# Two-layer token mixer with product-key expert feed-forward, sparse and dense

A Trainium2 kernel in Tile, and a series of changes to it. Each change is traced through the code, then its result is given.

Each of two layers mixes a 512-token group and a 128-token group, then routes every token through product keys and adds a weighted sum of expert rows. `sparse_peer` serves 128 tokens at a time: indirect DMAs from `nc.gpsimd` fetch rows into the "g" slots, the vector engine takes dot products, and it (in `weighted`) or the tensor engine (in `multiplied`) forms the sums. `dense_peer` serves the other 384 tokens by running all 128 expert blocks on the tensor engine and multiplying by gates that are read back from DRAM. `found` builds those gates with one-hot matmuls and stores them in `gd`; in layer 1 the first tile's gates are instead scattered with accumulation into the zeroed `gz`, one head's 16 scatters per batch, with a fence between batches. Python generators interleave the streams; their order comes from tracked reads and writes, from the slots of shared tags, and from manual edges such as `after`, `follow` and `behind`.

## The inputs

The reference program's inputs, by name, type and shape:

~~~text
x_prompt: float32 [1, 512, 1024]
x_sample: float32 [8, 16, 1024]
cache_conv: float32 [1, 8, 2, 512]
cache_k: float32 [1, 8, 128, 2, 64]
cache_v: float32 [1, 8, 128, 2, 64]
state_hgrn: float32 [1, 8, 8, 128, 128]
norm_mix: float32 [2, 1024]
norm_ffn: float32 [2, 1024]
even_w_in: float32 [1, 1024, 2304]
even_conv_w: float32 [1, 3, 512]
even_q_gain: float32 [1, 64]
even_k_gain: float32 [1, 64]
even_sinks: float32 [1, 8]
even_w_out: float32 [1, 1024, 1024]
hgrn_w_in: float32 [1, 1024, 4096]
hgrn_lb: float32 [2, 1024]
hgrn_out_gain: float32 [1, 1024]
hgrn_w_out: float32 [1, 1024, 1024]
peer_w_query: float32 [2, 1024, 2048]
peer_sub_keys: float32 [2, 8, 2, 128, 128]
peer_u: float32 [2, 16384, 1024]
peer_v: float32 [2, 16384, 1024]
~~~

## The kernel

This version passes the check below. Parts that the changes do not touch are left out, as marked.

~~~python
from contextlib import ExitStack
import concourse.bass as bass
import concourse.tile as tile
from concourse import mybir
from concourse._compat import with_exitstack
from concourse.masks import make_identity
F32 = mybir.dt.float32
F32R = mybir.dt.float32r
I32 = mybir.dt.int32
U32 = mybir.dt.uint32
U16 = mybir.dt.uint16
AF = mybir.ActivationFunctionType
OP = mybir.AluOpType
AX = mybir.AxisListType
EPS = 1e-6
NEG = -1e30
LOW = -3e38
NG = 6
NZ = 3
PACE = ((4,4,4,0)*10+(4,)*90,(3,))
THR = (1, 1, 1)
GM, GR, GS = ((4,),(1,)*40+(2,)*60), (8,8), (8,8)
KT = (1, 0)
LATER = 1000
ORDER = ('SSPSPSPSPSPPPPPPPPSPSPPPSPSPSPSS','SPPP'*50)
K0, SN = 56, (1,)
PS = 1000
SW2 = [('g', 'g', 'g')]
SB2 = ['s']
SW1, S1T = ('u4', 'uh', 'xa'), ('lay', 'lays', 'lay')
SHARE = (3, 3)
FR = (0, 1)
MK = 1
WB = dict(p=['y0','y1'],r=['y2','y3','s','y5'],o=['y4'])
KB = (0, 40)
LD = (1000, 0)
PO = (0, 1)
PEO = (0, 1)
LG = 4
DEEP = (54, 126)
LW = (1000, 1000)
RS = 0
SUM = dict(s=(None, "xn"), t=("vm", "vm"))
KQ = (-1, -1)
SC = (0, 1)
FE = ((12, 5, 72), (12, 10, 94))
class Group:
    def __init__(self, name, x, c0, n, tiles):
        self.name, self.x, self.c0, self.n, self.tiles = name, x, c0, n, tiles
    def xk(self, k):
        return self.x[:, k, self.c0:self.c0 + self.n]
@with_exitstack
def kernel_body(ctx: ExitStack, tc: tile.TileContext, t: dict):
    nc = tc.nc
    V, S, P, T, Y = nc.vector, nc.scalar, nc.gpsimd, nc.tensor, nc.sync
    con = ctx.enter_context(tc.tile_pool(name="con", bufs=1))
    sb = ctx.enter_context(tc.tile_pool(name="sb", bufs=1))
    ps = ctx.enter_context(tc.tile_pool(name="ps", bufs=1, space=bass.MemoryType.PSUM))
    dr = ctx.enter_context(tc.tile_pool(name="dr", bufs=1, space=bass.MemoryType.DRAM))
    BUFS = {"u4": 2, "uh": 2, "lo": 2, "v4": 4, "vh": 2, "w3": 2, "ge": 2, "g8": 2,
            "nat": 2, "g": NG, "sq": 2, "at": 2, "ai": 5, "vm": 1, "bt": 2, "bi": 2, "el": 2, "els": 2, "ln": 1,
            "gatea": 3, "mr": 1, "xa": 2, "xb": 4}
    def tl(tag, shape, dt=F32, name=None):
        return sb.tile(shape, dt, name=name or tag, tag=tag, bufs=BUFS.get(tag, 1))
    banks, turn = {}, {}
    def bank(tag):
        return ps.tile([128, 512], F32, name="p" + tag, tag=tag, bufs=1)
    def gps(who):
        turn[who] = turn.get(who, -1) + 1
        return bank(banks[who][turn[who] % len(banks[who])])
    cons = con.tile([128, 78], F32, name="cons")
# ... lines 72 to 77 left out
    xs = con.tile([128, 8, 128], F32, name="xs")
    Y.dma_start(xs, t["xT"][:, :, 512:640])
    xp = con.tile([128, 8, 512], F32, name="xp")
    Y.dma_start(xp, t["xT"][:, :, 0:512])
    GP = Group("p", xp, 0, 512, [(128 * i, "p", i) for i in range(4)])
    GS_ = Group("s", xs, 0, 128, [(0, "s", 0)])
    GT = Group("t", xp, 0, 128, [(0, "p", 0)])
    GA = Group("a", xp, 128, 384, [(128 * i, "p", i + 1) for i in range(3)])
    ident = con.tile([128, 128], F32, name="ident")
    make_identity(nc, ident)
    identr = con.tile([128, 128], F32R, name="identr")
    V.tensor_copy(identr, ident)
    ones = con.tile([128, 128], F32, name="ones")
    V.memset(ones, 1.0)
    ones2 = con.tile([128, 128], F32, name="ones2")
# ... lines 93 to 95 left out
    iota = con.tile([128, 128], F32, name="iota")
    P.iota(iota, pattern=[[1, 128]], base=0, channel_multiplier=0, allow_small_or_imprecise_dtypes=True)
    iota16 = iota[:, 0:16]
    qgain8 = con.tile([128, 1], F32, name="qgain8")
    V.tensor_scalar(qgain8, cons[:, 44:45], 0.125, None, op0=OP.mult)
    kgain = cons[:, 45:46]
    blk = con.tile([128, 128], F32, name="blk")
    P.memset(blk, 1.0)
    bview = blk.rearrange("p (b i) -> p b i", i=16)
    P.affine_select(bview, bview, pattern=[[-16, 8], [0, 16]], compare_op=OP.is_ge, fill=0.0,
                    base=0, channel_multiplier=1)
    P.affine_select(bview, bview, pattern=[[16, 8], [0, 16]], compare_op=OP.is_ge, fill=0.0,
                    base=15, channel_multiplier=-1)
    trib = con.tile([128, 128], F32, name="trib")
    P.affine_select(trib, blk, pattern=[[1, 128]], compare_op=OP.is_ge, fill=0.0,
                    base=0, channel_multiplier=-1)
    pblk = con.tile([128, 8], F32, name="pblk")
    V.tensor_reduce(pblk, bview, axis=AX.X, op=OP.add)
    V.tensor_scalar(pblk, pblk, 1.0 / 16, None, op0=OP.mult)
    par = con.tile([128, 2], F32, name="par")
    V.tensor_reduce(par, pblk.rearrange("p (g e) -> p e g", e=2), axis=AX.X, op=OP.add)
    scanm = con.tile([128, 512], F32, name="scanm")
    V.memset(scanm, 1.0)
    V.memset(scanm[:, 0:512:16], 0.0)
    lbt = con.tile([128, 6, 8], F32, name="lbt")
# ... lines 121 to 126 left out
    V.tensor_tensor(lbt[:, 1], lbt[:, 1], lbt[:, 3], op=OP.mult)
    V.tensor_tensor(lbt[:, 2], lbt[:, 2], lbt[:, 3], op=OP.mult)
    V.tensor_tensor(lbt[:, 4], lbt[:, 1], lbt[:, 2], op=OP.add)
    V.tensor_tensor(lbt[:, 4], lbt[:, 4], lbt[:, 1], op=OP.subtract)
    V.tensor_scalar(lbt[:, 5], lbt[:, 4], -1.0, 1.0, op0=OP.mult, op1=OP.add)
    lb, oml = lbt[:, 4], lbt[:, 5]
    place = con.tile([128, 2], F32, name="place")
    P.iota(place[:, 0:1], pattern=[[1, 1]], base=0, channel_multiplier=1, allow_small_or_imprecise_dtypes=True)
    for g in range(3):
        V.tensor_scalar(place[:, 1:2], place[:, 0:1], g * (32.0 * 128 * 128) + 32, 32.0 * 128 * 128 - 32,
                        op0=OP.is_ge, op1=OP.mult)
        V.tensor_tensor(place[:, 0:1], place[:, 0:1], place[:, 1:2], op=OP.add)
    gz = dr.tile([4, 128, 128, 32], F32, name="gz", tag="gz", bufs=1)
    zero = con.tile([128, 128], F32, name="zero")
    stone = con.tile([1, 1], F32, name="stone")
    fills = []
    def cleared():
        while mark[0] is None:
            yield 1
        after(V.memset(zero, 0.0))
        flat = gz.rearrange("g p k t -> (g p k t)").rearrange("(p r c) -> p r c", p=128, c=128)
        for i in range(0, 128, 32):
            fills.append(Y.dma_start(flat[:, i:i + 32], zero[:, None].to_broadcast([128, 32, 128])))
            for _ in range(6):
                yield 1
    def behind(ins, others):
        for d in others:
            tc.add_manual_dep(ins.ins, d.ins.name, mybir.DependencyInfo(
                mybir.DependencyClass.Sync, mybir.DependencyReason.DATA), reason="gates in DRAM")
    zring = []
    for i in range(NZ):
        z = con.tile([128, 2, 63], F32, name=f"zr{i}")
        V.memset(z, 0.0)
        zring.append(z)
    lay = tl("lay", [128, 1536])
    lays = tl("lays", [128, 512])
    kTz = {"p": [lay[:, 512 * g:512 * g + 512] for g in range(2)], "s": [lays[:, 128 * g:128 * g + 128] for g in range(2)]}
    vnat = {"p": lay[:, 1024:1536].rearrange("p (s d) -> p s d", s=4), "s": lays[:, None, 256:384]}
    mask_s = lays[:, 384:512]
    for z in kTz.values():
# ... lines 167 to 172 left out
    def follow(ins, m):
        tc.add_manual_dep(ins.ins, m.ins.name, mybir.DependencyInfo(
            mybir.DependencyClass.NoSync, mybir.DependencyReason.SCHED_ONLY), reason="order")
    tg = {"s": dict(w=[('g', 'uh', 'lo')], sq="g", r="g", v="g", a="g", x="g"),
          "p": dict(w=("u4", "uh", "lo"), sq="sq", r="pa", v="pb", a="w3", x="ge")}
    def small(tag, n, name=None):
        return tl(tag, [128, 512 if n > 128 or tag != "idf" else 128], name=name)[:, :n]
    def rsqrt(who, src, n, inv, out):
        vn = small(tg[who]["v"], n, "rs_v")
# ... lines 182 to 192 left out
    def split(hi, lo, src):
        S.activation(hi, src, AF.Copy)
        return V.tensor_tensor(lo, src, hi.bitcast(F32), op=OP.subtract)
    def xhl_tile(G):
        if G is GP:
            w = [tl(tag, [128, 2, 512], F32R, name="xhl") for tag in ("xa", "xa", "xb", "xb", "xb", "xb", "xc", "xd")]
            return lambda v, k: w[k][:, v]
        w = [tl("nat", [128, 8, 128], F32R, name=f"xhl{v}") for v in range(2)]
        return lambda v, k: w[v][:, k]
# ... lines 202 to 217 left out
    def halves(tags, shape, src):
        raw = tl(tags[0], shape, name="wraw")
        Y.dma_start(raw, src)
        hi = tl(tags[1], shape, F32R, name="whi")
        lo = tl(tags[2], shape, F32R, name="wlo")
        d = split(hi, lo, raw)
        if tags[0] == "u4":
            mark[0] = d
        marks.append(d)
        return hi, lo
    def product2(p, w, xhl, first=None):
        for xv, wv in ((0, 0), (1, 0), (0, 1)):
            for k in range(8):
                m = T.matmul(p, w[wv][:, k], xhl(xv, k), start=(k == 0 and xv == wv), stop=(k == 7 and wv == 1))
                if first is not None:
                    follow(m, first)
                    first = None
    def product(p, w, xhl):
        for k in range(8):
            T.matmul(p, w[0][:, k], xhl(0, k), start=(k == 0), stop=False)
            T.matmul(p, w[0][:, k], xhl(1, k), start=False, stop=False)
            T.matmul(p, w[1][:, k], xhl(0, k), start=False, stop=(k == 7))
    def linear(xhl, src):
        w = halves(("u4", "uh", "lo"), [128, 8, 128], src)
        p = gps("p")
        product(p, w, xhl)
        return p
# ... lines 245 to 259 left out
    def turned(rows, nb):
        q = gps("s").rearrange("p (b c) -> p b c", b=4)
        for b in range(nb):
            T.transpose(q[:, b], rows[:, 128 * b:128 * b + 128], ident)
        return q
    def split_mix(hl, mix, ks):
        for k in ks:
            split(hl(0, k), hl(1, k), mix(k))
# ... lines 268 to 287 left out
    def qk_norm(who, raw, n):
        sq = small(tg[who]["sq"], n, "qsq")
        S.activation(sq, raw, AF.Square)
        q2 = gps(who)[:, :n]
        T.matmul(q2, ones2, sq, start=True, stop=True)
        r = small(tg[who]["r"], n, "qr")
        rsqrt(who, q2, n, 1.0 / 64, r)
        return r
    def put_keys(who, raw, r, n):
        for g in range(2):
            pr = slice(64 * g, 64 * g + 64)
            V.scalar_tensor_tensor(kTz[who][g][pr], raw[pr], kgain[pr], r[pr], op0=OP.mult, op1=OP.mult)
    def conv(o, u, c):
        V.tensor_scalar(o, u[0], convw[:, 0, c:c + 1], None, op0=OP.mult)
        for j in (1, 2):
            V.scalar_tensor_tensor(o, u[j], convw[:, j, c:c + 1], o, op0=OP.mult, op1=OP.add)
# ... lines 304 to 512 left out
    def hgrn(G, gs):
# ... lines 514 to 527 left out
        def lins(u):
# ... lines 529 to 543 left out
            yield (kt, kd, qt, vi, el)
        def gate(u):
            p = lin(3, u)
            S.activation(gs[:, u] if isp else gs[:, 4 * u:4 * u + 4].rearrange("p h t -> p (h t)"), p, AF.Silu)
            yield 1
        who = "r" if isp else "s"
        t4 = lambda a: a.rearrange("p (j c) -> p j c", j=4)
        def turn4(out, src):
            p = gps(who)
            for j in range(4):
                T.transpose(p[:, 128 * j:128 * j + 128], src[:, 128 * j:128 * j + 128], ident)
            S.activation(out, p, AF.Copy)
        def masked(vi):
            vm = tl("vm", [128, 4, 2, 128])
            for e in range(2):
                S.activation(vm[:, :, e], t4(vi), AF.Copy, scale=par[:, e:e + 1])
            return vm
        def update(j, cur, nxt, kd, vm, el):
            for r in range(4):
                kv = gps(who)
                rows = slice(32 * r, 32 * r + 32)
                T.matmul(kv[:, 0:256], kd[rows, 128 * j:128 * j + 128], vm[rows, j].rearrange("p e c -> p (e c)"),
                         start=True, stop=True, tile_position=(32 * r, 0))
                for b in range(2 * r, 2 * r + 2):
                    d = V.scalar_tensor_tensor(nxt(b), cur(b), el[:, 8 * j + b:8 * j + b + 1],
                                               kv[:, 128 * (b % 2):128 * (b % 2) + 128], op0=OP.mult, op1=OP.add)
            mark[0] = d if MK else mark[0]
# ... lines 571 to 675 left out
        yield from out_proj(G, hl, t["wo1"], r)
    def best(sv, si, w):
        V.max(out=sv[:, 0:8], in_=w)
        V.max_index(out=si[:, 0:8], in_max=sv[:, 0:8], in_values=w)
        m = tl("mr", [128, 128])[:, :w.shape[-1]]
        V.match_replace(out=m, in_to_replace=sv[:, 0:8], in_values=w, imm_value=LOW)
        V.max(out=sv[:, 8:16], in_=m)
        V.max_index(out=si[:, 8:16], in_max=sv[:, 8:16], in_values=m)
    def route_p(l, xhl, sv, si):
        for hp in range(16):
            if hp % 8 == 0:
                kt = tl("v4", [128, 8, 128], name="keys")
                Y.dma_start(kt, t["keys"][l, :, hp:hp + 8])
            q = small("ge", 512, "qq")
            S.activation(q, linear(xhl, t["wq"][l, hp]), AF.Copy)
            s = gps("p")
            for a in range(4):
                T.matmul(s[:, 128 * a:128 * a + 128], q[:, 128 * a:128 * a + 128], kt[:, hp % 8], start=True, stop=True)
            for a in range(4):
                best(sv[:, a, hp], si[:, a, hp], s[:, 128 * a:128 * a + 128])
            yield 1
    def route_s(l, xhl, sv, si, kt_tag):
        for m in range(4):
            if m % 2 == 0:
# ... lines 700 to 709 left out
            yield 1
    def select(name, sv, si, quad):
        cv = tl("cv", [128, 8, 16])
        ci = tl("ci", [128, 8, 16], U32)
        kf = tl("pb", [128, 2, 8, 16], name="kf")
        s5 = sv.rearrange("p (h s) k -> p h s k", s=2)
        i5 = si.rearrange("p (h s) k -> p h s k", s=2)
        cand = tl(quad, [128, 8, 112], name="cand")
        V.tensor_tensor(cand[:, :, 0:64].rearrange("p h (i j) -> p h i j", i=4),
                        s5[:, :, 0, 0:4, None].to_broadcast([128, 8, 4, 16]),
                        s5[:, :, 1, None, :].to_broadcast([128, 8, 4, 16]), op=OP.add)
        V.tensor_tensor(cand[:, :, 64:112].rearrange("p h (i j) -> p h i j", i=12),
                        s5[:, :, 0, 4:16, None].to_broadcast([128, 8, 12, 4]),
                        s5[:, :, 1, None, 0:4].to_broadcast([128, 8, 12, 4]), op=OP.add)
        for g in range(8):
            best(cv[:, g], ci[:, g], cand[:, g])
        cf = ci.rearrange("p h k -> p (h k)")
        iu = tl("pa", [128, 3, 128], U32, name="iu")
        V.tensor_scalar(iu[:, 0], cf, 4, None, op0=OP.logical_shift_right)
        V.tensor_scalar(iu[:, 1], cf, 2, None, op0=OP.logical_shift_right)
        V.scalar_tensor_tensor(iu[:, 0], iu[:, 1], 12.0, iu[:, 0], op0=OP.subtract, op1=OP.max)
        V.tensor_scalar(iu[:, 1], cf, 3, None, op0=OP.bitwise_and)
        V.tensor_scalar(iu[:, 2], cf, 12, None, op0=OP.bitwise_and)
        V.scalar_tensor_tensor(iu[:, 2], cf, 64.0, iu[:, 2], op0=OP.is_lt, op1=OP.mult)
        V.tensor_tensor(iu[:, 1], iu[:, 1], iu[:, 2], op=OP.add)
        for side in range(2):
            for hh in range(2):
                hs = slice(4 * hh, 4 * hh + 4)
                oh = tl(quad, [128, 64, 16], name="oh")
                V.tensor_tensor(oh, iu[:, side, 64 * hh:64 * hh + 64, None].to_broadcast([128, 64, 16]),
                                iota16[:, None, :].to_broadcast([128, 64, 16]), op=OP.is_equal)
                o4 = oh.rearrange("p (h k) i -> p h k i", h=4)
                V.tensor_tensor(o4, o4, i5[:, hs, side, None, :].to_broadcast([128, 4, 16, 16]), op=OP.mult)
                V.tensor_reduce(kf[:, side, hs].rearrange("p h k -> p (h k)"), oh, axis=AX.X, op=OP.add)
        gate = tl("gate" + name, [128, 8, 16])
        V.tensor_tensor(gate, cv, cv[:, :, 0:1].to_broadcast([128, 8, 16]), op=OP.subtract)
        S.activation(gate, gate, AF.Exp)
        gsum = tl("gsum", [128, 8])
        V.tensor_reduce(gsum, gate, axis=AX.X, op=OP.add)
        V.reciprocal(gsum, gsum)
        V.tensor_tensor(gate, gate, gsum[:, :, None].to_broadcast([128, 8, 16]), op=OP.mult)
        k2 = kf.rearrange("p s h k -> p s (h k)")
        return k2[:, 0], k2[:, 1], gate.rearrange("p h k -> p (h k)")
    def sparse_peer(G, l, xhl, sv, si, quad, acc=None):
        who = G.name
        xn = tl("xn", [128, 1024], name="xnn")
        for hf in range(2):
            p = gps(who)
            for u in range(4):
                for v in range(2):
                    T.matmul(p[:, 128 * u:128 * u + 128], xhl(v, 4 * hf + u), identr, start=(v == 0), stop=(v == 1))
            S.activation(xn[:, 512 * hf:512 * hf + 512], p, AF.Copy)
        k1, k2, gate = select(who, sv, si, quad)
        idf = tl("idf", [128, 128])
        V.scalar_tensor_tensor(idf, k1, 128.0, k2, op0=OP.mult, op1=OP.add)
        idt = None
        if acc is None:
            tp = gps(who)[:, :128]
            T.transpose(tp, idf, ident)
            idt = tl("bt", [128, 128], I32, name="idt")
            V.tensor_copy(idt, tp)
        yield 1
        idx = tl("bi", [128, 128], I32, name="idx")
        after(V.tensor_copy(idx, idf))
        w = tl("wact", [128, 128])
        rows = []
        for s in range(128 + LG):
            if s < 128:
                rows.append(tl("g", [128, 1024], name="gu"))
                P.indirect_dma_start(out=rows[s], out_offset=None, in_=t["u"][l],
                                     in_offset=bass.IndirectOffsetOnAxis(ap=idx[:, s:s + 1], axis=0))
            if s >= LG:
                g = rows[s - LG]
                d = V.tensor_tensor_reduce(out=g, in0=g, in1=xn, scale=1.0, scalar=0.0, op0=OP.mult, op1=OP.add,
                                           accum_out=w[:, s - LG:s - LG + 1])
                if paced[0] == 2:
                    after(d, 4 - s % 4)
                elif s % 4 == 0 and paced[0]:
                    after(d)
            yield 1
        S.activation(w, w, AF.Gelu)
        V.tensor_tensor(w, w, gate, op=OP.mult)
        if acc is not None:
            yield from weighted(G, l, idx, w, acc)
        else:
            yield from multiplied(G, l, idt, w)
    def put(G, l, hf, t0, n, q):
        xv = G.x[:, 4 * hf:4 * hf + 4, G.c0 + t0:G.c0 + t0 + n]
        V.tensor_tensor(xv, xv, q, op=OP.add)
        if l and t0 + n == 128:
            o0 = 512 if G is GS_ else G.c0
            Y.dma_start(t["o_y"][:, 4 * hf:4 * hf + 4, o0:o0 + 128], G.x[:, 4 * hf:4 * hf + 4, G.c0:G.c0 + 128])
    def weighted(G, l, idx, w, acc):
        y = tl(acc, [128, 1024], name="yv")
        rows = []
        for s in range(128 + LG):
            if s < 128:
                rows.append(tl("g", [128, 1024], name="gv"))
                P.indirect_dma_start(out=rows[s], out_offset=None, in_=t["v"][l],
                                     in_offset=bass.IndirectOffsetOnAxis(ap=idx[:, s:s + 1], axis=0))
            if s >= LG:
                e = s - LG
                if e == 0:
                    d = V.tensor_scalar(y, rows[e], w[:, e:e + 1], None, op0=OP.mult)
                else:
                    d = V.scalar_tensor_tensor(y, rows[e], w[:, e:e + 1], y, op0=OP.mult, op1=OP.add)
                if paced[0] == 2:
                    after(d, 4 - s % 4)
                elif s % 4 == 0 and paced[0]:
                    after(d)
            yield 1
        for hf in range(2):
            q = gps("v").rearrange("p (k q) -> p k q", k=4)
            for u in range(4):
                T.transpose(q[:, u], y[:, 512 * hf + 128 * u:512 * hf + 128 * u + 128], ident)
            put(G, l, hf, 0, 128, q)
    def multiplied(G, l, idt, w):
        tp = gps("v")[:, :128]
        T.transpose(tp, w, ident)
        wT = tl("wT", [128, 4, 32])
        S.activation(wT.rearrange("p c j -> p (c j)"), tp, AF.Copy)
        tok = [64 * rd + 32 * c + j for rd in range(2) for j in range(32) for c in range(2)]
        rows = []
        for s in range(128 + LG):
            if s < 128:
                rows.append(tl("g", [128, 1024], name="gv"))
                P.indirect_dma_start(out=rows[s], out_offset=None, in_=t["v"][l],
                                     in_offset=bass.IndirectOffsetOnAxis(ap=idt[:, tok[s]:tok[s] + 1], axis=0))
            yield 1
            if s < LG:
                continue
            i, c = tok[s - LG], (s - LG) % 2
            rd, j = i // 64, i % 32
            if c == 0:
                if j == 0:
                    y = gps("v")
                z = zring[j % NZ]
                d = V.tensor_copy(z[:, :, 31:32], wT[:, 2 * rd:2 * rd + 2, j:j + 1])
                if paced[0] == 2:
                    after(d, 4 - 2 * (j % 2))
                elif j % 2 == 0 and paced[0]:
                    after(d)
            for hf in range(2):
                q0 = 64 * hf + 32 * c
                T.matmul(y[q0:q0 + 32], z[:, c, 31 - j:63 - j], rows[s - LG][:, 512 * hf:512 * hf + 512], start=(j == 0),
                         stop=(j == 31), skip_group_check=True, tile_position=(0, q0))
            if j < 31 or c == 0:
                continue
            ys = tl("ln", [128, 512], name="ys")
            S.activation(ys, y, AF.Copy)
            q = gps("v").rearrange("p (k q) -> p k q", k=4)
            for u in range(4):
                T.transpose(q[:, u], ys[:, 128 * u:128 * u + 128], ident)
            for hf in range(2):
                put(G, l, hf, 64 * rd, 64, q[:, :, 64 * hf:64 * hf + 64])
    def dense_peer(l, xhl, sv, si):
        G = GA
        n = G.n
        FIRST, EACH, NA = FE[l]
        AHEAD = list(range(128 - NA, 128))
        nt = len(G.tiles)
        gd = dr.tile([n // 32, 128, 128, 32], F32, name="gd", tag="gd", bufs=1)
        sd = dr.tile([len(AHEAD), 128, n], F32, name="sd", tag="sd", bufs=1)
        early = iter(AHEAD)
        def ahead(m):
            for _ in range(m):
                k = next(early, None)
                if k is None:
                    return
                w = halves(("u4", "uh", "lo"), [128, 8, 128], t["uT"][l, k])
                i = AHEAD.index(k)
                s = gps("h")[:, :n]
                product(s, w, xhl)
                ge = small("ge", n)
                S.activation(ge, s, AF.Gelu)
                Y.dma_start(sd[i], ge)
        def found(a, k1, k2, gate):
            tr = []
            for v, sc in ((k1, 1.0), (k2, 1.0), (gate, 1.0), (k1, -1.0), (gate, -2.0)):
                if sc > 0:
                    tp = gps("a")[:, :128]
                    T.transpose(tp, v, ident)
                d = tl("ai", [128, 128], name="tr")
                S.activation(d, tp if sc > 0 else tr[0 if v is k1 else 2], AF.Copy, scale=sc)
                tr.append(d)
            k1T, k2T, gT, nk1, ng = tr
            if FR[l]:
                gh = tl("sq", [128, 512], F32R, name="gh")
                split(gh[:, 0:128], ng, gT)
            for q in range(4):
                st = [tl("g8", [128, 64, 32], name=f"st{i}") for i in range(2)]
                for q2 in range(4):
                    t0 = 32 * q + 8 * q2
                    oh = tl("vm" if FR[l] else "vh", [128, 8, 128], name="ohb")
                    V.tensor_tensor(oh, iota[:, None, :].to_broadcast([128, 8, 128]),
                                    k2T[:, t0:t0 + 8, None].to_broadcast([128, 8, 128]), op=OP.is_equal)
                    if FR[l]:
                        e1 = tl("nat", [128, 8, 128], F32R, name="e1")
                        V.tensor_tensor(e1, iota[:, None, :].to_broadcast([128, 8, 128]),
                                        k1T[:, t0:t0 + 8, None].to_broadcast([128, 8, 128]), op=OP.is_equal)
                        ohh = tl("vh", [128, 8, 128], F32R, name="ohh")
                        V.tensor_tensor(ohh, oh, gh[:, t0:t0 + 8, None].bitcast(F32).to_broadcast([128, 8, 128]), op=OP.mult)
                    for t4 in range(2):
                        p = gps("a").rearrange("p (t k) -> p t k", t=4)
                        ats = tl("at", [128, 4, 128], F32R if FR[l] else F32, name="oha")
                        for u in range(4):
                            tt = t0 + 4 * t4 + u
                            at = ats[:, u]
                            if FR[l]:
                                o = 4 * t4 + u
                                S.activation(at, oh[:, o], AF.Copy, scale=ng[:, tt:tt + 1])
                                T.matmul(p[:, u], ohh[:, o], e1[:, o], start=True, stop=False)
                                T.matmul(p[:, u], at, e1[:, o], start=False, stop=True)
                                continue
                            if u % SHARE[l] == SHARE[l] - 1:
                                S.activation(at, iota, AF.Abs, bias=nk1[:, tt:tt + 1])
                                S.activation(at, at, AF.Relu, bias=gT[:, tt:tt + 1], scale=ng[:, tt:tt + 1])
                            else:
                                V.tensor_scalar(at, iota, k1T[:, tt:tt + 1], gT[:, tt:tt + 1],
                                                op0=OP.is_equal, op1=OP.mult)
                            T.matmul(p[:, u], oh[:, 4 * t4 + u], at, start=True, stop=True)
                        o0 = 8 * q2 + 4 * t4
                        for i in range(2):
                            S.activation(st[i][:, :, o0:o0 + 4].rearrange("p k t -> p t k"),
                                         p[:, :, 64 * i:64 * i + 64], AF.Copy)
                for i in range(2):
                    Y.dma_start(gd[4 * a + q, :, 64 * i:64 * i + 64, :], st[i])
                yield 1
        def spread(k1, k2, gate):
            at = tl("idf", [128, 128], name="at0")
            V.scalar_tensor_tensor(at, k2, 128.0, k1, op0=OP.mult, op1=OP.add)
            V.tensor_scalar(at, at, 32.0, place[:, 0:1], op0=OP.mult, op1=OP.add)
            ati = tl("bt", [128, 128], I32, name="ati")
            V.tensor_copy(ati, at)
            flat = gz.rearrange("g p k (t o) -> (g p k t) o", o=1)
            last = fills
            for h in range(9):
                f = P.memset(stone, 0.0)
                behind(f, last)
                if fences:
                    follow(f, fences[-1])
                fences.append(f)
                last = []
                for j in range(16 * h, min(16 * h + 16, 128)):
                    d = P.indirect_dma_start(out=flat, out_offset=bass.IndirectOffsetOnAxis(ap=ati[:, j:j + 1], axis=0),
                                             in_=gate[:, j:j + 1], in_offset=None, compute_op=OP.add)
                    tc.declare_no_dep(d.ins, group="gz", reason="other elements")
                    tc.add_to_no_dep_group("gz", d.ins)
                    follow(d, f)
                    last.append(d)
        fences = []
        for _ in range(FIRST):
            ahead(1)
            yield 1
        if SC[l]:
            spread(*select("a", sv[:, 0], si[:, 0], "v4"))
        for a in range(SC[l], nt):
            for _ in found(a, *select("a", sv[:, a], si[:, a], "v4")):
                ahead(EACH)
                yield 1
        ahead(len(AHEAD))
        yp = [[bank(f"y{2 * a + hf}") for hf in range(2)] for a in range(nt)]
        gch = {}
        mult = [None, None]
        def scores(k):
# ... lines 975 to 978 left out
            else:
                w = halves(("u4", "uh", "lo"), [128, 8, 128], t["uT"][l, k])
                s = bank("b" if k < KB[l] and k % 2 else "s")[:, :n]
                product2(s, w, xhl, mult[1] if PEO[l] else None) if PO[l] else product(s, w, xhl)
                S.activation(ge, s, AF.Gelu)
            if k % 4 == 0:
                gch[k // 4] = tl("g8", [128, n // 32, 4, 32], name="gch")
                if SC[l]:
                    behind(Y.dma_start(gch[k // 4][:, 0:4], gz[:, :, k:k + 4, :].rearrange("g p k t -> p g k t")), fences[-1:])
                g0 = 4 * SC[l]
                Y.dma_start(gch[k // 4][:, g0:], gd[g0:, :, k:k + 4, :].rearrange("g p k t -> p g k t"))
            g3 = ge.rearrange("p (g t) -> p g t", t=32)
            marks.append(None)
            marks[-1] = mult[0] = V.tensor_tensor(g3, g3, gch[k // 4][:, :, k % 4], op=OP.mult)
            wt = tl(("w3", "nat")[k % 2] if deep else "w3", [128, 2, 384], F32R, name="wt")[:, :, :n]
            marks.append(split(wt[:, 0], wt[:, 1], ge))
            return wt
        def values(k):
            return halves(("v4", "vh", "lo"), [128, 1024], t["v"][l][128 * k:128 * k + 128])
        def combine(k, wt, vh):
            for wv, vv in ((0, 0), (1, 0), (0, 1)):
                for a in range(nt):
                    for hf in range(2):
                        mult[1] = T.matmul(yp[a][hf], wt[:, wv, 128 * a:128 * a + 128], vh[vv][:, 512 * hf:512 * hf + 512],
                                 start=(k == 0 and wv == 0 and vv == 0), stop=(k == 127 and vv == 1))
        todo = iter(range(128))
        wts, vhs = {}, {}
        for k in range(128):
            while len(wts) <= (2 if DEEP[l] > k + 2 else 1):
                j = next(todo, None)
                if j is None:
                    break
                wts[j] = scores(j)
                if DEEP[l] <= j + 1 and j not in vhs:
                    vhs[j] = values(j)
            for j in (k, k + 1):
                if j < 128 and j not in vhs:
                    vhs[j] = values(j)
            combine(k, wts.pop(k), vhs[k])
            mark[0] = mult[0]
            yield 1
        for a, (c0, kind, i) in enumerate(G.tiles):
            for hf in range(2):
                ys = tl("vh", [128, 512], name="ys")
                S.activation(ys, yp[a][hf], AF.Copy)
                q = bank(f"y{2 * a + hf}").rearrange("p (k q) -> p k q", k=4)
                for u in range(4):
                    T.transpose(q[:, u], ys[:, 128 * u:128 * u + 128], ident)
                xv = G.x[:, 4 * hf:4 * hf + 4, G.c0 + c0:G.c0 + c0 + 128]
                V.tensor_tensor(xv, xv, q, op=OP.add)
                if l:
                    Y.dma_start(t["o_y"][:, 4 * hf:4 * hf + 4, G.c0 + c0:G.c0 + c0 + 128], xv)
    mark, paced = [None], [False]
    def after(ins, back=0):
        m = marks[-back] if back and len(marks) >= back else mark[0]
        if m is not None:
            tc.add_manual_dep(ins.ins, m.ins.name, mybir.DependencyInfo(
                mybir.DependencyClass.NoSync, mybir.DependencyReason.SCHED_ONLY), reason="order")
    gathers, late, later = [], [], [LATER]
    def gather(n):
        for _ in range(n):
            at = tc.cur_priority
            tc.cur_priority = at + later[0]
            while gathers:
                try:
                    next(gathers[0])
                    break
                except StopIteration:
                    gathers.pop(0)
            tc.cur_priority = at
    def chain_s(l):
        if l == 0:
            yield from even_s(None)
        else:
            yield from hgrn(GS_, tl("xc", [128, 8, 128], name="gss"))
        xhl = rmsnorm(GS_, 1 + 2 * l)
        tags = S1T if l else ("g", "g", "g")
        top = tl(tags[1], [128, 384], name="tops")
        sv = top[:, 0:256].rearrange("p (h k) -> p h k", k=16)
        si = top[:, 256:384].bitcast(U16).rearrange("p (h k) -> p h k", k=16)
        yield from route_s(l, xhl, sv, si, tags[0])
        sp = sparse_peer(GS_, l, xhl, sv, si, tags[2], SUM["s"][l])
        next(sp)
        gathers.append(sp)
        yield 1
    def mixer_p(l):
        if l == 0:
            mixt = [tl("v4", [128, 2, 512], name=f"mix{i}") for i in range(4)]
            yield from even_p(mixt)
        else:
            yield from hgrn(GP, GsP([tl("v4", [128, 2, 512], name=f"gs{i}") for i in range(4)]))
    class GsP:
        def __init__(self, w):
            self.w = w
        def __getitem__(self, key):
            return self.w[key[1] // 2][:, key[1] % 2]
    banks.update({"s": ["b", "y5"], "p": ["y0", "y1", "y2", "y3", "y4", "s"], "v": ["b"], "t": ["y4"]})
    cs = chain_s(0)
    for l in range(2):
        if l:
            tg["p"].update(sq="w3", r="ge", v="ge", a="g8")
            banks.update(WB)
        order = iter(ORDER[l])
        clears = cleared() if SC[l] else iter(())
        mp = mixer_p(l)
        mk, mark[0], paced[0] = 0, None, THR[0]
        later[0] = LW[l]
        while True:
            w = next(order, "P")
            next(clears, None)
            if w == "S":
                if cs is not None:
                    next(cs, None)
                continue
            if next(mp, None) is None:
                break
            if gathers:
                gather(GM[l][mk % len(GM[l])])
                mk += 1
                if l and mk == PS:
                    banks["p"] = ["y0", "y1", "s"]
        for _ in clears:
            pass
        for _ in cs or ():
            pass
        paced[0] = False
        later[0] = LATER
        xhl = rmsnorm(GP, 1 + 2 * l)
        banks.update({"p": ["y0", "y1", "y2", "y3"], "a": ["y0", "y1", "y2", "y3"], "h": ["s", "y5"]})
        sv, si = tl("v4", [128, 4, 16, 16], name="sv"), tl("w3", [128, 4, 16, 16], U16, name="si")
        xa = lambda v, k, xhl=xhl: xhl(v, k)[:, 128:512]
        xt = lambda v, k, xhl=xhl: xhl(v, k)[:, 0:128]
        de = dense_peer(l, xa, sv[:, 1:4], si[:, 1:4])
        for i, _ in enumerate(route_p(l, xhl, sv, si)):
            if i < FE[l][0]:
                next(de)
            gather(GR[l])
        if SC[l]:
            next(de)
            gather(GS[l])
        spt = sparse_peer(GT, l, xt, sv[:, 0], si[:, 0], "v4", SUM["t"][l])
        next(spt)
        if KT[l] < 0:
            gathers.append(spt)
        for i in range(12 - 5 * SC[l]):
            next(de)
            if i == KQ[l]:
                gathers.append(spt)
            gather(GS[l])
        mark[0], paced[0] = None, THR[1 + l]
        marks.clear()
        later[0] = LD[l]
        if l == 0:
            banks.update({"s": ["s"], "u": ['b']})
            tg["s"] = dict(w=[SW1], sq="sq", r="pa", v="pb", a="idf", x="pa")
            cs = chain_s(1)
        for k, _ in enumerate(de):
            if k == KT[l]:
                gathers.append(spt)
            if l or gathers and (gathers[0] is spt or cs is not None):
                gather(PACE[l][k % len(PACE[l])])
            if l == 0 and cs is not None and k >= K0:
                if spt not in gathers:
                    tg["s"]["w"] = SW2
                    banks["s"] = SB2
                    if late and next(late[0], None) is None:
                        late.pop(0)
                for _ in range(SN[k % len(SN)]):
                    if cs is not None and next(cs, None) is None:
                        cs = None
        if l == 0:
            while late:
                for _ in late.pop(0):
                    pass
# ... lines 1153 to 1159 left out
def kernel(**inputs):
# ... lines 1161 to 1164 left out
    C = np.ascontiguousarray
    def blocks(w):
        return C(w.reshape(8, 128, -1, 128).transpose(2, 1, 0, 3))
    def col(v):
        return v.reshape(8, 128).T
# ... lines 1170 to 1176 left out
    cons = np.concatenate(
        [col(a["norm_mix"][0]), col(a["norm_ffn"][0]), col(a["norm_mix"][1]), col(a["norm_ffn"][1]),
         a["even_conv_w"][0].reshape(3, 4, 128).transpose(2, 0, 1).reshape(128, 12),
         np.tile(a["even_q_gain"][0], 2)[:, None], np.tile(a["even_k_gain"][0], 2)[:, None],
# ... lines 1181 to 1208 left out
    for k, v in ins.items():
        t[k] = nc.dram_tensor(k, v.shape, mybir.dt.from_np(v.dtype), kind="ExternalInput").ap()
    for k, s in outs.items():
        t[k] = nc.dram_tensor(k, s, F32, kind="ExternalOutput").ap()
# ... lines 1213 to 1231 left out
~~~

## The check

Each version is built for the chip and then run in the instruction-level simulator with its race detector on. The run must end, and the outputs must be finite and agree with the reference within bounds. A version can fail by a data race (a PSUM bank conflict among them), a semaphore race, a deadlock, NaN or inf, wrong values, a read of memory that it has not written, or a refusal by the build. The simulator fills memory that was never written with NaN and refuses most reads of bytes that still belong to an earlier tile. Tile gives a tile its slot at its first write; tiles of one tag take their slots in the order in which the code first writes them, while other ready work may be reordered; a deadlock over slots is found when the kernel is built.

## Change 1, to the kernel above

~~~diff
--- before.py
+++ after.py
@@ -1113,14 +1113,11 @@
             if i < FE[l][0]:
                 next(de)
             gather(GR[l])
-        if SC[l]:
-            next(de)
-            gather(GS[l])
         spt = sparse_peer(GT, l, xt, sv[:, 0], si[:, 0], "v4", SUM["t"][l])
         next(spt)
         if KT[l] < 0:
             gathers.append(spt)
-        for i in range(12 - 5 * SC[l]):
+        for i in range(12):
             next(de)
             if i == KQ[l]:
                 gathers.append(spt)
~~~

The change drops the separate `next(de)` and `gather` that preceded `sparse_peer` when `SC[l]` is set, and steps `de` twelve times afterwards in both layers. Two things are to be checked: whether the "idf" slot passes between `idf` of `spt` and `at0` of `spread` without a circular wait, and whether the `combine` passes traced before `marks.clear()` need nothing traced after it.

The tag "idf" has one slot. `next(spt)` runs `sparse_peer` to its first yield and writes `idf`; the reader `after(V.tensor_copy(idx, idf))` stands beyond that yield. `KT[1]` is 0 and `KQ[1]` is -1, so `spt` joins `gathers` only in the last loop. The next `next(de)` runs `spread`, whose `at0` is second in line for the slot.

The 12 `FIRST` yields are spent during `route_p`. Of the twelve steps after `next(spt)`, two `found` tiles take eight, so four trace `combine` for blocks 0 to 3. `mark[0]` is then cleared, and the next pass sets `mark[0] = mult[0]`, a gate multiply of `scores`, before `spt` resumes.

`after` therefore puts the copy behind that multiply. The multiply needs `gch`, whose `gz` load stands behind `fences[-1:]`. That fence stands behind scatters that read `ati`, and `ati` is copied from `at0`. `at0` waits for the "idf" slot, which only the copy frees. The circle is closed.

Verdict: it deadlocks.

Result: the version deadlocked.

~~~text
DeadlockException: Deadlock detected!
Tile at0_23693 (needed by I-23694, InstTensorScalarPtr from kernel.py::940) is waiting for a slot of tag 'idf' of pool 'sb' (bufs=1); all of that tag's slots are held by idf_23606.
Tile kf_24093 (needed by I-24156, InstTensorReduce from kernel.py::743) is waiting for a slot of tag 'pb' of pool 'sb' (bufs=1); all of that tag's slots are held by kf_23610.
Tile oh_24165 (needed by I-24166, InstTensorTensor from kernel.py::739) is waiting for a slot of tag 'v4' of pool 'sb' (bufs=4); all of that tag's slots are held by oh_24153, oh_24157, oh_24161, sv_21629.
Tile wraw_28611 (needed by I-28612, InstDMACopy from kernel.py::220) is waiting for a slot of tag 'u4' of pool 'sb' (bufs=2); all of that tag's slots are held by wraw_28486, wraw_28547.
[cut]
~~~

## Change 2, to the kernel above

~~~diff
--- before.py
+++ after.py
@@ -43,7 +43,7 @@
 SUM = dict(s=(None, "xn"), t=("vm", "vm"))
 KQ = (-1, -1)
 SC = (0, 1)
-FE = ((12, 5, 72), (12, 10, 94))
+FE = ((12, 5, 72), (12, 8, 82))
 class Group:
     def __init__(self, name, x, c0, n, tiles):
         self.name, self.x, self.c0, self.n, self.tiles = name, x, c0, n, tiles
@@ -59,7 +59,7 @@
     dr = ctx.enter_context(tc.tile_pool(name="dr", bufs=1, space=bass.MemoryType.DRAM))
     BUFS = {"u4": 2, "uh": 2, "lo": 2, "v4": 4, "vh": 2, "w3": 2, "ge": 2, "g8": 2,
             "nat": 2, "g": NG, "sq": 2, "at": 2, "ai": 5, "vm": 1, "bt": 2, "bi": 2, "el": 2, "els": 2, "ln": 1,
-            "gatea": 3, "mr": 1, "xa": 2, "xb": 4}
+            "gatea": 2, "mr": 1, "xa": 2, "xb": 4}
     def tl(tag, shape, dt=F32, name=None):
         return sb.tile(shape, dt, name=name or tag, tag=tag, bufs=BUFS.get(tag, 1))
     banks, turn = {}, {}
@@ -137,16 +137,16 @@
                         op0=OP.is_ge, op1=OP.mult)
         V.tensor_tensor(place[:, 0:1], place[:, 0:1], place[:, 1:2], op=OP.add)
     gz = dr.tile([4, 128, 128, 32], F32, name="gz", tag="gz", bufs=1)
-    zero = con.tile([128, 128], F32, name="zero")
+    zero = con.tile([128, 256], F32, name="zero")
     stone = con.tile([1, 1], F32, name="stone")
     fills = []
     def cleared():
         while mark[0] is None:
             yield 1
         after(V.memset(zero, 0.0))
-        flat = gz.rearrange("g p k t -> (g p k t)").rearrange("(p r c) -> p r c", p=128, c=128)
-        for i in range(0, 128, 32):
-            fills.append(Y.dma_start(flat[:, i:i + 32], zero[:, None].to_broadcast([128, 32, 128])))
+        flat = gz.rearrange("g p k t -> (g p k t)").rearrange("(p r c) -> p r c", p=128, c=256)
+        for i in range(0, 64, 16):
+            fills.append(Y.dma_start(flat[:, i:i + 16], zero[:, None].to_broadcast([128, 16, 256])))
             for _ in range(6):
                 yield 1
     def behind(ins, others):
@@ -936,10 +936,10 @@
                     Y.dma_start(gd[4 * a + q, :, 64 * i:64 * i + 64, :], st[i])
                 yield 1
         def spread(k1, k2, gate):
-            at = tl("idf", [128, 128], name="at0")
+            at = tl("ai", [128, 128], name="at0")
             V.scalar_tensor_tensor(at, k2, 128.0, k1, op0=OP.mult, op1=OP.add)
             V.tensor_scalar(at, at, 32.0, place[:, 0:1], op0=OP.mult, op1=OP.add)
-            ati = tl("bt", [128, 128], I32, name="ati")
+            ati = tl("ai", [128, 128], I32, name="ati")
             V.tensor_copy(ati, at)
             flat = gz.rearrange("g p k (t o) -> (g p k t) o", o=1)
             last = fills
@@ -961,9 +961,7 @@
         for _ in range(FIRST):
             ahead(1)
             yield 1
-        if SC[l]:
-            spread(*select("a", sv[:, 0], si[:, 0], "v4"))
-        for a in range(SC[l], nt):
+        for a in range(nt):
             for _ in found(a, *select("a", sv[:, a], si[:, a], "v4")):
                 ahead(EACH)
                 yield 1
@@ -1113,14 +1111,11 @@
             if i < FE[l][0]:
                 next(de)
             gather(GR[l])
-        if SC[l]:
-            next(de)
-            gather(GS[l])
         spt = sparse_peer(GT, l, xt, sv[:, 0], si[:, 0], "v4", SUM["t"][l])
         next(spt)
         if KT[l] < 0:
             gathers.append(spt)
-        for i in range(12 - 5 * SC[l]):
+        for i in range(12 - 4 * SC[l]):
             next(de)
             if i == KQ[l]:
                 gathers.append(spt)
~~~

The change sends all three tiles through `found`, drops the `spread` call, widens `zero`, and adjusts `FE`, tags, buffer counts and the stepping of `de`. Two things are to be checked: whether the four `fills` together still zero every element of `gz`, and whether what `scores` loads into `gch[k // 4][:, 0:4]` is the first tile's gates.

`gz` has 4 × 128 × 128 × 32 = 2,097,152 elements. `flat` views them as 128 partitions of 64 rows of 256, and `range(0, 64, 16)` issues four fills of 16 rows each from a `zero` that is memset over all 256 columns. Four times 16 is 64, so every element becomes zero and the first place holds.

`SC[1]` is still 1. In layer 1 `scores` therefore loads `gch[k // 4][:, 0:4]` from `gz`, and `g0 = 4 * SC[l]` makes the other load start at group 4 of `gd`. The first tile's gates now go through `found` with `a` equal to 0, which stores them in groups 0 to 3 of `gd`, outside that load. The scatters into `gz` live in `spread`, whose call is gone; `fences` is empty, so `behind` adds no edge.

The multiply by `gch` sets the first 128 of the 384 columns of `ge` to zero in every block. Tokens 128 to 255 of the 512-token group get no layer-1 expert sum, and `o_y` is wrong for them.

Verdict: it gives wrong values.

Result: the version gave wrong values.

~~~text
output 0 (1, 512, 1024): relative error 3.526e-02 (under 2e-2 is asked for); farthest at (0, 148, 81): 73.85970306396484 for 146.30227661132812
output 1 (8, 16, 1024): relative error 1.617e-05 (under 2e-2 is asked for); farthest at (3, 9, 681): 84.3141098022461 for 84.3551254272461
output 2 (1, 1, 2, 512): relative error 6.309e-07 (under 2e-2 is asked for); farthest at (0, 0, 0, 455): -39.17162322998047 for -39.171566009521484
output 3 (1, 1, 128, 2, 64): relative error 4.472e-07 (under 2e-2 is asked for); farthest at (0, 0, 73, 1, 54): 43.8978385925293 for 43.89775848388672
output 4 (1, 1, 128, 2, 64): relative error 4.383e-07 (under 2e-2 is asked for); farthest at (0, 0, 54, 1, 15): 8.318316459655762 for 8.31832504272461
[cut]
~~~

## Change 3, to the kernel above

~~~diff
--- before.py
+++ after.py
@@ -43,7 +43,7 @@
 SUM = dict(s=(None, "xn"), t=("vm", "vm"))
 KQ = (-1, -1)
 SC = (0, 1)
-FE = ((12, 5, 72), (12, 10, 94))
+FE = ((12, 5, 72), (12, 8, 82))
 class Group:
     def __init__(self, name, x, c0, n, tiles):
         self.name, self.x, self.c0, self.n, self.tiles = name, x, c0, n, tiles
@@ -59,7 +59,7 @@
     dr = ctx.enter_context(tc.tile_pool(name="dr", bufs=1, space=bass.MemoryType.DRAM))
     BUFS = {"u4": 2, "uh": 2, "lo": 2, "v4": 4, "vh": 2, "w3": 2, "ge": 2, "g8": 2,
             "nat": 2, "g": NG, "sq": 2, "at": 2, "ai": 5, "vm": 1, "bt": 2, "bi": 2, "el": 2, "els": 2, "ln": 1,
-            "gatea": 3, "mr": 1, "xa": 2, "xb": 4}
+            "gatea": 2, "mr": 1, "xa": 2, "xb": 4}
     def tl(tag, shape, dt=F32, name=None):
         return sb.tile(shape, dt, name=name or tag, tag=tag, bufs=BUFS.get(tag, 1))
     banks, turn = {}, {}
@@ -137,16 +137,14 @@
                         op0=OP.is_ge, op1=OP.mult)
         V.tensor_tensor(place[:, 0:1], place[:, 0:1], place[:, 1:2], op=OP.add)
     gz = dr.tile([4, 128, 128, 32], F32, name="gz", tag="gz", bufs=1)
-    zero = con.tile([128, 128], F32, name="zero")
+    zero = con.tile([128, 256], F32, name="zero")
+    V.memset(zero, 0.0)
     stone = con.tile([1, 1], F32, name="stone")
     fills = []
     def cleared():
-        while mark[0] is None:
-            yield 1
-        after(V.memset(zero, 0.0))
-        flat = gz.rearrange("g p k t -> (g p k t)").rearrange("(p r c) -> p r c", p=128, c=128)
-        for i in range(0, 128, 32):
-            fills.append(Y.dma_start(flat[:, i:i + 32], zero[:, None].to_broadcast([128, 32, 128])))
+        flat = gz.rearrange("g p k t -> (g p k t)").rearrange("(p r c) -> p r c", p=128, c=256)
+        for i in range(0, 64, 16):
+            fills.append(Y.dma_start(flat[:, i:i + 16], zero[:, None].to_broadcast([128, 16, 256])))
             for _ in range(6):
                 yield 1
     def behind(ins, others):
@@ -936,10 +934,10 @@
                     Y.dma_start(gd[4 * a + q, :, 64 * i:64 * i + 64, :], st[i])
                 yield 1
         def spread(k1, k2, gate):
-            at = tl("idf", [128, 128], name="at0")
+            at = tl("ai", [128, 128], name="at0")
             V.scalar_tensor_tensor(at, k2, 128.0, k1, op0=OP.mult, op1=OP.add)
             V.tensor_scalar(at, at, 32.0, place[:, 0:1], op0=OP.mult, op1=OP.add)
-            ati = tl("bt", [128, 128], I32, name="ati")
+            ati = tl("ai", [128, 128], I32, name="ati")
             V.tensor_copy(ati, at)
             flat = gz.rearrange("g p k (t o) -> (g p k t) o", o=1)
             last = fills
@@ -1113,14 +1111,11 @@
             if i < FE[l][0]:
                 next(de)
             gather(GR[l])
-        if SC[l]:
-            next(de)
-            gather(GS[l])
         spt = sparse_peer(GT, l, xt, sv[:, 0], si[:, 0], "v4", SUM["t"][l])
         next(spt)
         if KT[l] < 0:
             gathers.append(spt)
-        for i in range(12 - 5 * SC[l]):
+        for i in range(12 - 4 * SC[l]):
             next(de)
             if i == KQ[l]:
                 gathers.append(spt)
~~~

The change clears `gz` from a wider `zero` set at start, moves `at0` and `ati` to tag "ai", cuts "gatea" to two slots, and runs `spread` after `next(spt)`. Two things are to be checked: whether every scatter into `gz` comes after all of `fills`, and whether the "ai" and "gatea" slots that `spread` takes are freed without a circular wait.

`cleared` appends four fills of 16 rows × 256 columns on 128 partitions, 2,097,152 elements in all, and `for _ in clears:` exhausts it before `dense_peer` is called. In `spread`, `last = fills`, so `behind(f, last)` gives the first `P.memset(stone, 0.0)` a Sync edge from all four. `follow(d, f)` puts each scatter behind its batch's memset on the same engine, and each later memset follows `fences[-1]`. The Trainium skill's PSUM page gives GpSimd a strict FIFO queue, so no scatter passes the first memset's wait.

Tag "ai" has five slots: `at0`, `ati`, then `k1T`, `k2T` and `gT` of the next `found`. `nk1` takes the slot of `at0` after the copy into `ati`. `ng` needs one more: that of `nk1`, which has no reader in layer 1 because `FR[1]` is 1, or that of `ati` after 128 scatters, which need `fills`, `ati` and `gate`. "gatea" has two slots; the second `gate` is freed by its transpose in `found`, so the third `gate` need not wait for the one those scatters release. `spt`, paused at its first yield, keeps `idf`, `xn` and its own "gatet" tile. Neither `spread` nor its `select` takes any of these, so its chain ends at `fills` and closes no circle.

Verdict: it passes the check.

Result: the version passed the check.

## Change 4, on top of change 3

~~~diff
--- before.py
+++ after.py
@@ -133,7 +133,7 @@
     place = con.tile([128, 2], F32, name="place")
     P.iota(place[:, 0:1], pattern=[[1, 1]], base=0, channel_multiplier=1, allow_small_or_imprecise_dtypes=True)
     for g in range(3):
-        V.tensor_scalar(place[:, 1:2], place[:, 0:1], g * (32.0 * 128 * 128) + 32, 32.0 * 128 * 128 - 32,
+        V.tensor_scalar(place[:, 1:2], place[:, 0:1], g * (32.0 * 128 * 128) + 32.0 * (g + 1), 32.0 * 128 * 128 - 32,
                         op0=OP.is_ge, op1=OP.mult)
         V.tensor_tensor(place[:, 0:1], place[:, 0:1], place[:, 1:2], op=OP.add)
     gz = dr.tile([4, 128, 128, 32], F32, name="gz", tag="gz", bufs=1)
@@ -1115,7 +1115,7 @@
         next(spt)
         if KT[l] < 0:
             gathers.append(spt)
-        for i in range(12 - 4 * SC[l]):
+        for i in range(12):
             next(de)
             if i == KQ[l]:
                 gathers.append(spt)
~~~

The change rewrites the threshold in the loop that builds `place`, and steps `de` twelve times after `next(spt)` in both layers. Two things are to be checked: whether `place` gives each of the 128 tokens the offset of its own group and column in `gz`, and whether the `combine` passes traced before `spt` resumes need no slot that `spt` holds.

Let B be 32 × 128 × 128 = 524,288; `place` starts as token p. At g = 0, tokens from 32 up become B + p − 32. At g = 1 the threshold is B + 64, which only tokens from 96 up reach, so 64 to 95 stay at B + 32 to B + 63. At g = 2 no token reaches 2B + 96. Token 64 + c at `k1` thus shares an element with token 32 + c at `k1` + 1 and the same `k2`.

A batch is one head's 16 scatters, exempted by `declare_no_dep` and fenced only at its ends. Its 32 token pairs with 16 × 16 picks, over eight heads, make 65,536 pairings on 16,384 experts, four meetings on average if the picks fall evenly. One scatter then reads in `gz` what another writes, with no wait between: a data race. The skill's DMA page says that an accumulate's write that lands between another's read and write is lost on the chip.

Group 3 also gets at most some gates of the last expert, a fault that only the later comparison meets. Of the twelve steps, eight end `found` and four trace `combine`; `spt` holds `idf`, `xn` and "gatet", none of which they take.

Verdict: it fails with a data race.

Result: the version failed with a data race.

~~~text
RaceCondition: Single-core race (core 0)
READ(gz_123) without proper synchronization with prior op WRITE(gz_123) that updates DMASW2_49 to 1568, but this READ only waited on DMASW2_49 >= 1552. Both are SDMA packets (numbered per (queue, engine) ring, over the whole run, in the order their producers registered them): prior is packet #778 on SWDGE queue 0 (qPoolDynamic) engine 7; current is packet #779 on SWDGE queue 0 (qPoolDynamic) engine 15: different SDMA engines of one queue, and nothing but a waited semaphore orders packets across engines. Remedy: wait the earlier DMA's semaphore before issuing the later one, or keep every packet [cut]
[cut]
~~~

## Change 5, on top of change 3

~~~diff
--- before.py
+++ after.py
@@ -42,8 +42,7 @@
 RS = 0
 SUM = dict(s=(None, "xn"), t=("vm", "vm"))
 KQ = (-1, -1)
-SC = (0, 1)
-FE = ((12, 5, 72), (12, 8, 82))
+FE = ((12, 5, 72), (12, 5, 82))
 class Group:
     def __init__(self, name, x, c0, n, tiles):
         self.name, self.x, self.c0, self.n, self.tiles = name, x, c0, n, tiles
@@ -138,10 +137,12 @@
         V.tensor_tensor(place[:, 0:1], place[:, 0:1], place[:, 1:2], op=OP.add)
     gz = dr.tile([4, 128, 128, 32], F32, name="gz", tag="gz", bufs=1)
     zero = con.tile([128, 256], F32, name="zero")
-    V.memset(zero, 0.0)
     stone = con.tile([1, 1], F32, name="stone")
     fills = []
     def cleared():
+        while mark[0] is None:
+            yield 1
+        after(V.memset(zero, 0.0))
         flat = gz.rearrange("g p k t -> (g p k t)").rearrange("(p r c) -> p r c", p=128, c=256)
         for i in range(0, 64, 16):
             fills.append(Y.dma_start(flat[:, i:i + 16], zero[:, None].to_broadcast([128, 16, 256])))
@@ -933,35 +934,10 @@
                 for i in range(2):
                     Y.dma_start(gd[4 * a + q, :, 64 * i:64 * i + 64, :], st[i])
                 yield 1
-        def spread(k1, k2, gate):
-            at = tl("ai", [128, 128], name="at0")
-            V.scalar_tensor_tensor(at, k2, 128.0, k1, op0=OP.mult, op1=OP.add)
-            V.tensor_scalar(at, at, 32.0, place[:, 0:1], op0=OP.mult, op1=OP.add)
-            ati = tl("ai", [128, 128], I32, name="ati")
-            V.tensor_copy(ati, at)
-            flat = gz.rearrange("g p k (t o) -> (g p k t) o", o=1)
-            last = fills
-            for h in range(9):
-                f = P.memset(stone, 0.0)
-                behind(f, last)
-                if fences:
-                    follow(f, fences[-1])
-                fences.append(f)
-                last = []
-                for j in range(16 * h, min(16 * h + 16, 128)):
-                    d = P.indirect_dma_start(out=flat, out_offset=bass.IndirectOffsetOnAxis(ap=ati[:, j:j + 1], axis=0),
-                                             in_=gate[:, j:j + 1], in_offset=None, compute_op=OP.add)
-                    tc.declare_no_dep(d.ins, group="gz", reason="other elements")
-                    tc.add_to_no_dep_group("gz", d.ins)
-                    follow(d, f)
-                    last.append(d)
-        fences = []
         for _ in range(FIRST):
             ahead(1)
             yield 1
-        if SC[l]:
-            spread(*select("a", sv[:, 0], si[:, 0], "v4"))
-        for a in range(SC[l], nt):
+        for a in range(nt):
             for _ in found(a, *select("a", sv[:, a], si[:, a], "v4")):
                 ahead(EACH)
                 yield 1
@@ -981,10 +957,7 @@
                 S.activation(ge, s, AF.Gelu)
             if k % 4 == 0:
                 gch[k // 4] = tl("g8", [128, n // 32, 4, 32], name="gch")
-                if SC[l]:
-                    behind(Y.dma_start(gch[k // 4][:, 0:4], gz[:, :, k:k + 4, :].rearrange("g p k t -> p g k t")), fences[-1:])
-                g0 = 4 * SC[l]
-                Y.dma_start(gch[k // 4][:, g0:], gd[g0:, :, k:k + 4, :].rearrange("g p k t -> p g k t"))
+                Y.dma_start(gch[k // 4], gd[:, :, k:k + 4, :].rearrange("g p k t -> p g k t"))
             g3 = ge.rearrange("p (g t) -> p g t", t=32)
             marks.append(None)
             marks[-1] = mult[0] = V.tensor_tensor(g3, g3, gch[k // 4][:, :, k % 4], op=OP.mult)
@@ -1077,13 +1050,11 @@
             tg["p"].update(sq="w3", r="ge", v="ge", a="g8")
             banks.update(WB)
         order = iter(ORDER[l])
-        clears = cleared() if SC[l] else iter(())
         mp = mixer_p(l)
         mk, mark[0], paced[0] = 0, None, THR[0]
         later[0] = LW[l]
         while True:
             w = next(order, "P")
-            next(clears, None)
             if w == "S":
                 if cs is not None:
                     next(cs, None)
@@ -1095,8 +1066,6 @@
                 mk += 1
                 if l and mk == PS:
                     banks["p"] = ["y0", "y1", "s"]
-        for _ in clears:
-            pass
         for _ in cs or ():
             pass
         paced[0] = False
@@ -1115,7 +1084,7 @@
         next(spt)
         if KT[l] < 0:
             gathers.append(spt)
-        for i in range(12 - 4 * SC[l]):
+        for i in range(12):
             next(de)
             if i == KQ[l]:
                 gathers.append(spt)
~~~

The change removes `SC`, `spread` and the reads of `gz`, so that all three tiles go through `found` and `gd` in both layers. Two things are to be checked: whether all twelve groups of `gd` are written before `scores` loads them into `gch`, and whether three `found` tiles after `next(spt)` get their "ai", "gatea" and "vm" slots without a circular wait.

`found` runs for `a` = 0, 1, 2 and `q` = 0 to 3, and stores `gd[4 * a + q, :, 64 * i:64 * i + 64, :]` for both `i`. Those 24 stores cover twelve groups and all 128 columns. `FIRST` uses 12 steps during `route_p`, and each `q` uses one of the twelve after `next(spt)`, so all 24 are traced there. `ahead(len(AHEAD))` and the first `scores` follow. The load of `gd[:, :, k:k + 4, :]` is a tracked read after those writes and waits for them.

Each `found` takes five "ai" tiles from five slots, and their readers lie inside the same `found`, so the next tile's five follow as it ends. "gatea" has two slots; the third `gate` takes the first's, freed by its transpose. "vm" has one slot, used in layer 1 by 16 `ohb` tiles per `found`, each freed by its `ohh` multiply and eight activations. `spt` writes `y` in "vm" inside `weighted`, after it joins `gathers` in the last loop. While paused it holds `idf`, `xn` and "gatet", none of which `found` or its `select` takes.

Verdict: it passes the check.

Result: the version passed the check.
